# A change to a kernel

A Trainium2 kernel in raw Bass. Each change is traced through the code before it is run; then its result is given, and at the end why.

## The inputs

From the reference program:

~~~python
D_MODEL = 1024
BATCH = 1
SEQ = 256
DEPTH = 2
HEAD_DIM = 64
DIL_PAIRS = ((128, 1), (512, 4), (2048, 16))
N_DIL_GROUPS = len(DIL_PAIRS)
DIL_HEADS_PER_GROUP = 4
DIL_HEADS = N_DIL_GROUPS * DIL_HEADS_PER_GROUP
SB_HEADS = 4
DIL_WIDTH = DIL_HEADS * HEAD_DIM
SB_WIDTH = SB_HEADS * HEAD_DIM
DIL_OUT_WIDTH = DIL_HEADS_PER_GROUP * HEAD_DIM
N_BRANCHES = 2
IN_COLS = 3 * DIL_WIDTH + 3 * SB_WIDTH + N_BRANCHES * D_MODEL
D_FF = 2816
CONV_WIDTH = 3
ROPE_THETA = 500000.0
ROPE_DIM = HEAD_DIM // 4
Q_BLOCK = 128
NORM_EPS = 1e-5
MAX_POS_OFFSET = 4096
MASK_VALUE = -1e30
DEPTH_2 = 1
D_MIX = D_MODEL
GDN_WIDTH = D_MIX // 2
GDN_HEAD_DIM = 128
GDN_HEADS = GDN_WIDTH // GDN_HEAD_DIM
GDN_CHUNK = 64
LRU_WIDTH = D_MIX - GDN_WIDTH
LRU_BLOCKS = 8
LRU_BLOCK_DIM = LRU_WIDTH // LRU_BLOCKS
LRU_C = 8.0
CONV_WIDTH_2 = 4
D_FF_2 = 4 * D_MODEL
EPS = 1e-6
SPLIT_SIZES = (3 * GDN_WIDTH, GDN_WIDTH, GDN_HEADS, GDN_HEADS, LRU_WIDTH, LRU_WIDTH)
IN_COLS_2 = sum(SPLIT_SIZES)
def setup_inputs(seed=0):
    out = dict(first_inputs(seed))
    for name, value in second_inputs(seed + 1).items():
        if name != "x":
            out[name + "_2"] = value
    return out
def setup_inputs(seed=0):
    import zlib
    import numpy as np
    out = dict(_drawn_inputs(seed))
    spreads = {}
    factors = {'conv_b': 3.338,
     'norm_mix_w_2': 3.584,
     'gdn_norm_w_2': 18.183,
     'lru_conv_b_2': 10.263,
     'lru_gate_a_b_2': 200.0,
     'lru_gate_x_b_2': 64.0,
     'norm_mlp_w_2': 11.406,
     'final_norm_w_2': 21.888}
    for name, (base, spread) in spreads.items():
        noise = np.random.default_rng([zlib.crc32(name.encode()), seed]).standard_normal(out[name].shape)
        drawn = base * np.exp(spread * noise) if base else spread * noise
        out[name] = __import__('jax').numpy.asarray(drawn.astype(out[name].dtype))
    for name, factor in factors.items():
        out[name] = (out[name] * factor).astype(out[name].dtype)
    return out
~~~

## The kernel

This version passes the check below. Parts that the changes do not touch are left out, as marked.

~~~python
from contextlib import ExitStack
import numpy as np
import concourse.bass as bass
from concourse import mybir
F32 = mybir.dt.float32
F32R = mybir.dt.float32r
I32 = mybir.dt.int32
ACT = mybir.ActivationFunctionType
ALU = mybir.AluOpType
P = 128
T = 256
NB = T // P
D = 1024
KD = D // P
# ... lines 15 to 25 left out
FF_TILES = FF // P
# ... lines 27 to 30 left out
GH = 4
# ... lines 32 to 60 left out
RAWS = 1
IDLE_TURNS = 12
SLAB = 2048
# ... lines 64 to 70 left out
def constants():
# ... lines 72 to 101 left out
        elif lv < LEVELS - 1:
            inner = below[:HALF, :HALF][:, c[0, :HALF] // b % 2 == 0]
            parts[f"neg_level{lv}"] = -1.0 * np.concatenate([inner, inner])
    pick = np.zeros((P, 15))
    pick[:, 7] = 1.0
    parts["pick"] = pick
    at = 0
    for name, a in parts.items():
        CONST_COLS[name] = (at, a.shape[1])
# ... lines 111 to 117 stand in the diff
    at = 0
    def put(name, rows):
        nonlocal at
        cols.append(rows)
        PARAM_COLS[name] = at
        at += rows.shape[1]
    def tiles(v):
        return np.reshape(v, (-1, P)).T
    for l in range(DEPTH):
# ... lines 127 to 152 left out
class Slab:
    def __init__(self, n, stage, src, chunks, cols, index):
        self.n, self.stage, self.src, self.chunks, self.cols, self.index = n, stage, src, chunks, cols, index
# ... lines 156 to 158 left out
class Plan:
    def __init__(self, w):
        self.slabs = []
# ... lines 162 to 196 left out
        for half, r in (("lru", GH * P), ("gdn", 0)):
            for c in range(4):
                self.add((2, "out", half), w["w_out_2"][0][r:r + LT * P, 256 * c:256 * c + 256], "xs")
        for half, (f0, n) in enumerate(PARTS2):
# ... lines 201 to 212 left out
        for s in self.slabs:
            if s.tiles:
                s.freed = ("main_tile", s.tiles[-1] + 1)
            s.raw = s.n < RAWS
            if s.raw:
# ... lines 218 to 243 left out
    READERS = {"s": ["s_tile"], "rope": ["q_swap", "q_cos"], "v": ["v_tile"], "vd": ["v_tile"], "gate": ["gate_raw"], "pa": ["ya_gated"],
               "pb": ["yb_gated"], "x": ["x_tile"], "xs": ["x_tile"], "fa": ["a_tile"], "fb": ["h_tile"], "conv": ["c_conv", "c_silu"],
# ... lines 246 to 255 left out
                room = 1 if kind in self.ALONE else 2
            room -= 1
            self.at.append((len(self.banks) - 1, len(self.banks[-1])))
            self.banks[-1].append(t)
    def tile(self, slab, kind):
        slab.tiles.append(len(self.readers))
        self.kinds.append(kind)
        pairs = []
        for name in self.READERS[kind]:
# ... lines 265 to 270 stand in the diff
    def due(self, name, value):
        fresh = value > self.covered.get(name, 0)
        if fresh:
            self.covered[name] = value
        return fresh
    def next(self, name, k=1):
        self.taken[name] = self.taken.get(name, 0) + k
        return self.taken[name]
    def one(self, name):
        self.sent[name] = self.sent.get(name, 0) + 1
        return 1
SEMS = [
    "load_consts", "load_rest", "load_params", "load_half", "load_x0", "load_x1", "load_x2", "load_x3", "load_pos", "load_rows", "load_lru", "stored",
    "slab_in0", "slab_in1", "slab_in2",
    "split_hi", "split_lo", "pool_lo", "main_tile", "first_piece",
    "x_turned", "x_tile", "square", "sq_added", "xg_full", "xg_hi", "xg_lo", "stat_sum", "var", "rs_guess", "rstd", "rtok_sum", "rtok",
# ... lines 287 to 301 left out
def build(nc, w, consts_d, params_d, lru_d, out):
    plan = Plan(w)
    with ExitStack() as ctx:
        S = {n: ctx.enter_context(nc.semaphore(n)) for n in SEMS}
        def sb(name, cols, dt=F32):
            return ctx.enter_context(nc.sbuf_tensor("sb_" + name, [P, cols], dt))[:, :]
        xt = sb("xt", KD * T)
        xg_hi = sb("xg_hi", KD * T, F32R)
        xg_lo = sb("xg_lo", KD * T, F32R)
        hid_both = sb("hid_both", 2 * HID * T, F32R)
        cst = sb("consts", CONSTS.shape[1])
        par = sb("params", PARAM_COLS["cols"])
# ... lines 314 to 320 left out
        raw = sb("raw", SLOTS * SLAB)
        w_hi = sb("w_hi", SLOTS * SLAB, F32R)
        w_lo = sb("w_lo", SLOTS * SLAB, F32R)
        psum = ctx.enter_context(nc.psum_tensor("psum", [P, 8, 512], F32))
        def C(name, a=0, b=None):
            at, n = CONST_COLS[name]
            return cst[:, at + a:at + (n if b is None else b)]
        def col(name, i=0):
            c = PARAM_COLS[name] + i
            return par[:, c:c + 1]
# ... lines 331 to 338 left out
        def tl(buf, i, n=T):
            return buf[:, i * n:(i + 1) * n]
        cut = Carve()
        x_in = scratch[:, 0:NB * D]
        qk = cut(12 * T)
        s_t = cut(4 * T)
        v_tok = cut(NB * 1024)
        gates = cut(16 * T)
        prob = cut(2 * 768)
        pT = cut(2 * 768)
        sb_log = cut(2 * 384)
        rope_swap = gates[:, 0:2 * T]
        xg_full = gates[:, 4 * T:4 * T + KD * T]
        mixA, mixB, mix32 = prob[:, 0:2 * T], pT[:, 0:4 * T], prob[:, 2 * T:6 * T]
        cut = Carve()
        AB = cut(4 * (T + 2))
        y_conv, s_silu, s_scaled, h32 = cut(4 * T), cut(4 * T), cut(4 * T), cut(4 * T)
        cut = Carve()
        qkv = cut(12 * T)
        z_t, lru_x, lru_g = cut(4 * T), cut(4 * T), cut(4 * T)
        mats = cut(4096)
        attn = cut(1024)
        v_tk = cut(1024)
        norm_rows = cut(1024)
        state = cut(512)
        cbuf = cut(4 * (T + 3))
# ... lines 365 to 378 left out
        def part(buf, s):
            i = s.n % SLOTS
            return buf[:, i * SLAB:i * SLAB + s.chunks * s.cols]
# ... lines 382 to 386 left out
        def turned(m):
            return psum[:, BANK_SC + m % 4, 0:T]
# ... lines 389 to 396 left out
        def xg_parts(i):
            return tl(xg_hi, i), tl(xg_lo, i)
        def hid_parts(first=0):
            return lambda i: (hid_hi(first + i), hid_lo(first + i))
        def by_chunk(buf, s):
            return part(buf, s).rearrange("p (k c) -> p k c", k=s.chunks)
# ... lines 403 to 447 left out
        HALVES = (slice(0, HALF), slice(HALF, P))
# ... lines 449 to 451 left out
            return buf[:, b * T + h * HALF:b * T + (h + 1) * HALF]
        def pair(b):
            return BANK_SC + 2 * b, BANK_SC + 2 * b + 1
        block = ctx.enter_context(nc.Block())
        @block.sync
        def _(eng):
            q = Count()
            eng.dma_start(cst[:, 0:EARLY], consts_d[:, 0:EARLY]).then_inc(S["load_consts"], 16)
            def load_x(n):
# ... lines 461 to 475 stand in the diff
                        eng.wait_ge(S[name], value)
                eng.dma_start(by_chunk(raw, s), s.src.rearrange("(k p) c -> p k c", p=P))\
# ... lines 478 to 484 stand in the diff
                    eng.dma_start(l_w, lru_d).then_inc(S["load_lru"], 16)
                if s.stage == (2, "up", 0) and s.index == 3:
                    if q.due("x_tile", KD + 24 * DEPTH + 2 * KD):
                        eng.wait_ge(S["x_tile"], KD + 24 * DEPTH + 2 * KD)
                    if q.due("hid_lo", LO_BEFORE_MLP):
                        eng.wait_ge(S["hid_lo"], LO_BEFORE_MLP)
                    eng.dma_start(gain_rows, w["final_norm_w_2"].unsqueeze(0).to_broadcast([P, D]))\
                        .then_inc(S["load_rows"], 16)
            for b, half in ((0, 1), (0, 0), (1, 1), (1, 0)):
                n = NB * b + half
                eng.wait_ge(S["y_tile" if half else "y_early"], b + 1)
                eng.dma_start(out[0, b * P:(b + 1) * P, half * 512:(half + 1) * 512],
                              tl(y_out, n, 512)).then_inc(S["stored"], 16)
            eng.wait_ge(S["stored"], 16 * len(Y_ORDER))
        @block.tensor
        def _(pe):
            q = Count()
            def mul(ps, lhsT, rhs, start=True, stop=True):
                return nc.tensor.matmul(ps, lhsT, rhs, start=start, stop=stop, skip_group_check=True)
            def sides(s, t, j):
                c = slice(j * P, j * P + P)
                ps = main_bank(t)[0:s.cols, :] if s.kind == "ba" else main_bank(t)
                return ps, c, lambda a: by_parity(a)[:, j, :] if s.kind == "vd" else a[:, c]
            def main_tile(s, t, j, act, base, k0=0, first=True, last=True, middle=None, chunks=None):
# ... lines 509 to 515 stand in the diff
                    if ahead:
                        for j, t in enumerate(s.tiles):
                            low_tile(s, t, j, act, chunks=chunks)
                if ahead:
                    return
                for j, t in enumerate(s.tiles):
                    low_tile(s, t, j, act)
                    between(2 * s.index + j)
            def high_tile(s, t, j, act, base, k0=0, first=True, middle=None, chunks=None):
                chunks = chunks or range(s.chunks)
                bank, half = plan.at[t]
                if first and chunks[0] == 0 and half == 0 and bank >= RING:
                    for before in plan.banks[bank - RING]:
# ... lines 529 to 536 stand in the diff
                    if q.due(act[1], base + k0 + k + 1):
                        pe.wait_ge(S[act[1]], base + k0 + k + 1)
                    if middle and k == 3 * s.chunks // 4:
                        middle()
                    starts = first and k == 0
                    if plan.kinds[t] in plan.WIDE:
                        mul(whole_bank(t), hi[:, k, c], hid_pair(act[2] + k0 + k), starts, False)
                        continue
                    ah, al = act[0](k0 + k)
                    if s.kind in ("v", "vd"):
# ... lines 547 to 552 left out
            def low_tile(s, t, j, act, k0=0, last=True, chunks=None):
                chunks = chunks or range(s.chunks)
                name, value = s.low
                if s.halved and j == 0:
                    value -= 1
                if q.due(name, value):
                    pe.wait_ge(S[name], value)
                lo = by_chunk(w_lo, s)
                ps, c, mine = sides(s, t, j)
                for k in chunks:
                    ends = last and k == s.chunks - 1
# ... lines 564 to 571 left out
                if last and chunks[-1] == s.chunks - 1:
# ... lines 573 to 577 left out
                    between(2 * s.index + j)
            def down(stage, base, n):
                for s in plan.stages[stage]:
                    last = s.index % 2 == 1
                    tiles = s.tiles if last else plan.slabs[s.n + 1].tiles
                    for j, t in enumerate(tiles):
                        mm = main_tile(s, t, j, hid, base, 0 if not last else n // 2, not last, last)
                    if not last:
                        mm.then_inc(S["first_piece"], 1)
# ... lines 587 to 592 stand in the diff
                if q.due("rstd", n):
                    pe.wait_ge(S["rstd"], n)
                for b in range(NB):
                    mm = mul(psum[:, BANK_T + 1, 384 + b:385 + b], RSTD[0:1, b * P:b * P + P], C("ones", 0, 1)[0:1, :])
                if parts:
                    for b in range(NB):
                        mm = mul(psum[:, BANK_T + 1, 386 + b:387 + b], by_parity(RSTD)[0:1, b, :],
                                 C("ones", 0, 1)[0:1, :])
                mm.then_inc(S["rtok_sum"], 1)
            xg = (xg_parts, "xg_lo", 0)
            hid = (hid_parts(), "hid_lo", 0)
            xg_base = hid_base = 0
            if q.due("load_consts", 16):
                pe.wait_ge(S["load_consts"], 16)
            for _ in range(IDLE_TURNS):
# ... lines 608 to 616 stand in the diff
                    t = s.tiles[j]
                    mm = mul(main_bank(t), by_chunk(raw, s)[:, k, j * P:j * P + P], tl(xg_full, k),
# ... lines 619 to 634 stand in the diff
                def sb_a(pair):
                    if q.due("load_rest", 16):
                        pe.wait_ge(S["load_rest"], 16)
                    if q.due("s_tile", 4 * (l + 1)):
                        pe.wait_ge(S["s_tile"], 4 * (l + 1))
                    if q.due("sb_min", 4 * l + 2 * pair):
                        pe.wait_ge(S["sb_min"], 4 * l + 2 * pair)
                    qs, ks = tl(s_t, pair), tl(s_t, 2 + pair)
                    for h in (2 * pair, 2 * pair + 1):
# ... lines 644 to 712 left out
                for s in plan.stages[(l, "in")]:
# ... lines 714 to 733 left out
                    if s.raw:
# ... lines 735 to 788 left out
            def norm_sums(first, src, read):
                if q.due(*read):
                    pe.wait_ge(S[read[0]], read[1])
                for c in range(4):
                    if q.due("e_square", first + c + 1):
                        pe.wait_ge(S["e_square"], first + c + 1)
# ... lines 795 to 925 left out
            for s in plan.stages[(2, "in")]:
# ... lines 927 to 980 left out
                if s.kind == "ba":
                    for chunks in (range(0, KD - 3), range(KD - 3, KD)):
                        main_tile(s, s.tiles[0], 0, xg, xg_base, chunks=chunks)
# ... lines 984 to 987 left out
            def residual():
                if q.due("x_tile", X_TOTAL):
                    pe.wait_ge(S["x_tile"], X_TOTAL)
                for n, (b, half) in enumerate(Y_ORDER):
                    for i in range(4):
                        nc.tensor.matmul(psum[:, Y_BANKS[n], i * P:i * P + P], tl(xt, 4 * half + i)[:, b * P:b * P + P],
                                         C("ident"), start=i == 0, stop=False, is_transpose=True, skip_group_check=True)
            def by_token(s, b):
                name, value = s.low
                if q.due(name, value):
                    pe.wait_ge(S[name], value)
                hi, lo = by_chunk(w_hi, s), by_chunk(w_lo, s)
                tokens = slice(b * P, b * P + P)
                for half in range(2):
                    c = slice(512 * half, 512 * half + 512)
# ... lines 1003 to 1014 left out
            for s in plan.stages[(2, "out", "lru")]:
                if s.index == 0:
                    for chunks in (range(0, 2), range(2, LT)):
                        for j, t in enumerate(s.tiles):
                            main_tile(s, t, j, (hid_parts(GH), "hid_lo", GH), hid_base, chunks=chunks)
# ... lines 1020 to 1048 left out
        def _(act):
# ... lines 1050 to 1053 left out
            def f(out_, in_, func, **kw):
                return nc.scalar.activation(out_, in_, func, **kw)
            def split(n):
                if n >= len(plan.slabs):
                    return
                s = plan.slabs[n]
                assert not s.raw
                if q.due(f"slab_in{n % SLOTS}", 16 * (n // SLOTS + 1)):
                    act.wait_ge(S[f"slab_in{n % SLOTS}"], 16 * (n // SLOTS + 1))
                if n >= SLOTS:
                    name, value = plan.slabs[n - SLOTS].freed
                    if q.due(name, value):
                        act.wait_ge(S[name], value)
                f(part(w_hi, s), part(raw, s), ACT.Copy).then_inc(S["split_hi"], 1)
# ... lines 1068 to 1072 left out
            def square_room(m, kinds=1, n=0):
                adds, sums = kinds * (KD - 1), kinds
                if m == 0:
                    if q.due("sq_added", q.taken.get("sq_added", 0)):
                        act.wait_ge(S["sq_added"], q.taken["sq_added"])
                    if q.due("stat_sum", q.taken.get("stat_sum", 0)):
                        act.wait_ge(S["stat_sum"], q.taken["stat_sum"])
                    if n == kinds - 1:
                        q.next("sq_added", adds)
                        q.next("stat_sum", sums)
                if m >= 2:
                    if q.due("sq_added", q.taken["sq_added"] - adds + kinds * (max(m - 2, 1) - 1) + n + 1):
                        act.wait_ge(S["sq_added"], q.taken["sq_added"] - adds + kinds * (max(m - 2, 1) - 1) + n + 1)
            def prep(m, gain, square_gain=None):
                act.wait_ge(S["x_tile"], q.next("x_tile"))
                if square_gain:
                    f(tl(xg_hi, m), tl(xt, m), ACT.Copy, scale=gain(m)).then_inc(S["xg_hi"], 1)
                for n in range(2 if square_gain else 1):
                    square_room(m, 2 if square_gain else 1, n)
                    kw = {} if n == 0 else {"scale": square_gain(m)}
                    f(tl(sq, 2 * n + m % 2), tl(xt, m), ACT.Square, **kw).then_inc(S["square"], 1)
                if not square_gain:
                    f(tl(xg_hi, m), tl(xt, m), ACT.Copy, scale=gain(m)).then_inc(S["xg_hi"], 1)
            def guess():
                act.preload_act_table_set(LOGEXP)
                act.wait_ge(S["var"], q.next("var"))
                f(GUESS, VAR, ACT.Ln).then_inc(S["act_step"], q.one("act_step"))
                act.wait_ge(S["act_step"], q.sent["act_step"])
                f(GUESS, GUESS, ACT.Exp, scale=-0.5).then_inc(S["rs_guess"], 1)
            def hid_high(i, src):
# ... lines 1103 to 1124 stand in the diff
            split(2)
            for l in range(DEPTH):
                guess()
                slabs = plan.stages[(l, "in")]
                for s in slabs:
                    tick = s.index - TICK0
                    def sb_tick(h):
                        if q.due("sb_z", 4 * l + h + 1):
                            act.wait_ge(S["sb_z"], 4 * l + h + 1)
# ... lines 1134 to 1138 left out
                        f(log, log, ACT.Exp, scale=-1.0).then_inc(S["act_step"], q.one("act_step"))
# ... lines 1140 to 1145 left out
                    def dil_turned(u):
                        if q.due("dil_turned", 8 * l + u + 1):
                            act.wait_ge(S["dil_turned"], 8 * l + u + 1)
                        f(pT_of(u), psum[:, BANK_T + u % 2, :], ACT.Copy).then_inc(S["dil_pT"], 1)
                    def dil_exp(u):
                        if q.due("dil_masked", 8 * l + u + 1):
                            act.wait_ge(S["dil_masked"], 8 * l + u + 1)
                        f(prob_of(u), prob_of(u), ACT.Exp, scale=-1.0,
                                 bias=dil_bias[:, u:u + 1], accum_out=dil_den[:, u:u + 1]).then_inc(S["dil_exp"], 1)
                    def take(s):
                        if s.kind in ("v", "vd"):
                            first = 0 if s.kind == "v" else NB
                            for j, t in enumerate(s.tiles):
# ... lines 1159 to 1163 left out
                                f(tl(v_tok, j, 1024)[:, v0:v0 + T], main_bank(t), ACT.Copy,
                                  scale=rtok[:, first + j:first + j + 1]).then_inc(S["v_tile"], 1)
# ... lines 1166 to 1184 left out
                    if tick <= 0:
                        take(s)
                        split(s.n + SLOTS)
                        if l == 0 and s.index == 1:
# ... lines 1189 to 1191 left out
                            f(COS, SINR, ACT.Sin, scale=0.5).then_inc(S["sine"], 1)
# ... lines 1193 to 1199 left out
                for i in range(2):
                    f(by_parity(hid_hi(10 + i)), parted(tl(psum[:, BANK_O, :], i)), ACT.Copy).then_inc(S["hid_hi"], 1)
                sbr, sa = plan.stages[(l, "proj")]
                for n, (kind, m) in enumerate(PROJ_ORDER):
# ... lines 1204 to 1206 left out
                    f(tl(gates, i), tl(gates, i), ACT.Sigmoid, bias=col(f"b_gate{l}", i)).then_inc(S["gate"], 1)
# ... lines 1208 to 1216 left out
                for s in plan.stages[(l, "out")]:
                    for j in range(2):
                        prep(2 * s.index + j, lambda m: col(f"norm_ffn{l}", m))
                    split_behind(s, 4)
                guess()
                for half, (f0, n) in enumerate(PARTS1):
                    for s in plan.stages[(l, "up", half)]:
# ... lines 1224 to 1226 left out
                        for j in range(2):
                            i = f0 + s.index // 2 * 2 + j
                            r = i % 4
                            if s.kind == "fa":
# ... lines 1231 to 1233 left out
                                f(tl(y_conv, r), tl(AB, r, T + 2)[:, 2:], ACT.Identity,
                                         scale=col(f"conv_w{l}", 2 * FF_TILES + i), bias=col(f"conv_b{l}", i))\
# ... lines 1236 to 1249 left out
                    for s in plan.stages[(l, "down", half)]:
                        if s.index == 7 and half == len(PARTS1) - 1:
                            split(s.n - 1 + SLOTS)
                        if s.index % 2 == 1:
                            for j in range(2):
                                m = s.index // 2 * 2 + j
                                if half < len(PARTS1) - 1:
                                    act.wait_ge(S["x_tile"], q.next("x_tile"))
                                elif l < DEPTH - 1:
                                    prep(m, lambda m: col(f"norm_mix{l + 1}", m))
                                else:
                                    prep(m, lambda m: gfg2[:, m:m + 1], lambda m: col("norm_final", m))
# ... lines 1262 to 1266 left out
            def soft_log(dst, src):
                f(dst, src, ACT.Abs).then_inc(S["act_step"], q.one("act_step"))
                act.wait_ge(S["act_step"], q.sent["act_step"])
                f(dst, dst, ACT.Exp, scale=-1.0).then_inc(S["act_step"], q.one("act_step"))
# ... lines 1271 to 1277 left out
            def row_guess():
# ... lines 1279 to 1281 left out
                f(N_GUESS, N_GUESS, ACT.Exp, scale=-0.5).then_inc(S["e_guess"], 1)
            last_level = 2 * (LEVELS - 1)
            def gates_of(i):
                if q.due("l_logits", i + 1):
                    act.wait_ge(S["l_logits"], i + 1)
                for n in range(2):
                    t = 2 * (i % 2) + n
                    f(tl(l_i if i // 2 else l_r, t), psum[:, BANK_O, n * T:n * T + T], ACT.Sigmoid,
                      bias=col("gate_x_b" if i // 2 else "gate_a_b", t)).then_inc(S["l_gates"], q.one("l_gates"))
            def v_token(b):
# ... lines 1292 to 1295 left out
                for h in range(GH):
                    ins = f(tl(v_tk, GH * b + h, P), psum[:, BANK_O, h * P:h * P + P], ACT.Copy,
                            scale=k_norm[:, GH * b + h:GH * b + h + 1])
                ins.then_inc(S["e_vtok"], 1)
            def new_values(b, dst):
# ... lines 1301 to 1304 left out
                for h in range(GH):
                    ins = f(tl(dst, h, P), psum[:, BANK_SC, h * P:h * P + P], ACT.Copy,
                            scale=k_gain[:, GH * b + h:GH * b + h + 1])
                ins.then_inc(S["e_new"], 1)
            def turned_x(lv):
                for b in range(NB):
# ... lines 1311 to 1314 left out
                    if lv == LEVELS - 1:
                        f(whole[HALVES[0], :, HALVES[1]], turned_[HALVES[0]], ACT.Copy).then_inc(S["e_xt"], 1)
                    elif lv == LEVELS - 2:
                        f(whole[HALVES[0], :, HALVES[0]], turned_[HALVES[0]], ACT.Copy)
                        f(whole[HALVES[1], :, HALVES[1]], turned_[HALVES[1]], ACT.Copy).then_inc(S["e_xt"], 1)
                    else:
                        f(tl(XC, b), psum[:, pair(b)[1], 0:T], ACT.Copy).then_inc(S["e_xt"], 1)
            def tap(s):
                act.wait_ge(S["c_tile"], q.next("c_tile", 2))
                for j, t in enumerate(s.tiles):
                    c = s.conv + j
                    lru = c >= 12
                    f(main_bank(t), tl(cbuf, c % 4, T + 3)[:, 3:],
                      ACT.Identity, scale=col("lru_conv", 3 * LT + c - 12) if lru else col("gdn_conv", 36 + c),
                      bias=col("lru_conv_b", c - 12) if lru else zero_col).then_inc(S["c_tap"], 1)
# ... lines 1330 to 1335 left out
            for s in plan.stages[(2, "in")]:
                n = s.index
                if n == 0:
                    split(s.n + SLOTS)
                    f(rate, par[:, PARAM_COLS["A_log"]:PARAM_COLS["A_log"] + GH], ACT.Exp).then_inc(S["e_rate"], 1)
                    soft_log(l_log, par[:, PARAM_COLS["a_param"]:PARAM_COLS["a_param"] + LT]).then_inc(S["l_log"], 1)
                if n == 1:
                    if q.due("ba_tile", 1):
                        act.wait_ge(S["ba_tile"], 1)
                    f(beta.rearrange("p (b c) -> p b c", b=NB), ba_v[:, :, 0:4], ACT.Exp, scale=-1.0).then_inc(S["e_beta"], 1)
# ... lines 1346 to 1371 left out
                if n == 4:
                    for b in range(NB):
                        if q.due("d_x0", b + 1):
                            act.wait_ge(S["d_x0"], b + 1)
                        f(tl(XX, b), psum[:, pair(b)[0], 0:T], ACT.Copy).then_inc(S["e_x"], 1)
# ... lines 1377 to 1379 left out
                if n == 5:
# ... lines 1381 to 1385 left out
                    f(k_guess, k_guess, ACT.Exp, scale=-0.5).then_inc(S["e_kguess"], 1)
# ... lines 1387 to 1391 left out
                    f(GUESS, GUESS, ACT.Exp, scale=-0.5).then_inc(S["rs_guess"], 1)
# ... lines 1393 to 1424 left out
                if n == 10:
# ... lines 1426 to 1432 left out
                    for t in range(LT):
                        f(l_a[t], tl(l_r, t), ACT.Exp, scale=l_rate[:, t:t + 1]).then_inc(S["l_decay"], q.one("l_decay"))
                    if q.due("d_state", 1):
                        act.wait_ge(S["d_state"], 1)
                    f(state, psum[:, BANK_SC + 1, :], ACT.Copy).then_inc(S["e_state"], 1)
                    if q.due("d_xt", last_level):
                        act.wait_ge(S["d_xt"], last_level)
                    for t in range(LT):
                        f(tl(l_t, t), tl(l_r, t), ACT.Tanh, scale=l_rate[:, t:t + 1]).then_inc(S["l_tanh"], q.one("l_tanh"))
# ... lines 1442 to 1446 left out
                if n == 11:
# ... lines 1448 to 1456 left out
                    f(l_scan, l_scan, ACT.Tanh, scale=GELU_C).then_inc(S["l_gelu"], 1)
                    if q.due("l_minus", 1):
                        act.wait_ge(S["l_minus"], 1)
                    f(l_t, l_t, ACT.Sqrt, scale=-1.0).then_inc(S["l_root"], 1)
# ... lines 1461 to 1483 left out
            q.next("x_tile", KD)
            for s in plan.stages[(2, "out", "gdn")]:
                if s.index == 1:
                    split(s.n + SLOTS)
                for j in range(2):
                    prep(2 * s.index + j, lambda m: col("norm_mlp", m))
# ... lines 1490 to 1492 left out
            for half, (f0, n) in enumerate(PARTS2):
# ... lines 1494 to 1499 left out
                for s in plan.stages[(2, "down", half)]:
                    if s.index % 2 == 1 and half < LAST:
                        for j in range(2):
                            act.wait_ge(S["x_tile"], q.next("x_tile"))
                    split(s.n + SLOTS)
            act.preload_act_table_set(LOGEXP)
            for b in range(NB):
                for half in range(2):
                    act.wait_ge(S["y_sum"], NB * b + half + 1)
                    f(tl(sq, half, 512), psum[:, Y_BANKS[NB * b + half], :], ACT.Square, scale=D ** -0.5,
# ... lines 1510 to 1513 left out
                f(Y_GUESS[:, b:b + 1], Y_GUESS[:, b:b + 1], ACT.Exp, scale=-0.5).then_inc(S["y_guess"], 1)
                act.wait_ge(S["y_gained"], b + 1)
                act.wait_ge(S["y_rs"], b + 1)
                f(tl(y_out, NB * b, 512), tl(y_out, NB * b, 512), ACT.Copy, scale=Y_RS[:, b:b + 1]).then_inc(S["y_early"], 1)
        @block.vector
        def _(dve):
            q = Count()
            v = nc.vector
            def stt(out_, a, scalar, b, op0, op1):
                return v.scalar_tensor_tensor(out=out_, in0=a, scalar=scalar, in1=b, op0=op0, op1=op1)
            def split(n):
# ... lines 1525 to 1532 stand in the diff
                        c = slice(j * P, j * P + P)
                        v.tensor_tensor(lo[:, :, c], whole[:, :, c], hi[:, :, c].bitcast(F32), ALU.subtract)\
                            .then_inc(S["split_lo"], 1)
                    return
                v.tensor_tensor(part(w_lo, s), part(raw, s), part(w_hi, s).bitcast(F32), ALU.subtract)\
                    .then_inc(S["split_lo"], 1)
            def x_low(m, gain):
                dve.wait_ge(S["xg_hi"], q.next("xg_hi"))
                stt(tl(xg_lo, m), tl(xt, m), gain(m), tl(xg_hi, m).bitcast(F32), ALU.mult, ALU.subtract)\
                    .then_inc(S["xg_lo"], 1)
            def x_add(m, t):
                if q.due("main_tile", paired(t)):
                    dve.wait_ge(S["main_tile"], paired(t))
                if plan.kinds[t] == "xs":
                    v.tensor_tensor(tl(xt, m), tl(xt, m), main_bank(t), ALU.add).then_inc(S["x_tile"], 1)
                    return
                bank = whole_bank(t)
                v.tensor_tensor(tl(xt, m), tl(xt, m), bank[:, 0:T], ALU.add).then_inc(S["dve_step"], q.one("dve_step"))
                dve.wait_ge(S["dve_step"], q.sent["dve_step"])
                v.tensor_tensor(tl(xt, m), tl(xt, m), bank[:, T:2 * T], ALU.add).then_inc(S["x_tile"], 1)
# ... lines 1553 to 1595 left out
            def hid_low(i, src):
                dve.wait_ge(S["hid_hi"], q.next("hid_hi"))
                v.tensor_tensor(hid_lo(i), src, hid_hi(i).bitcast(F32), ALU.subtract).then_inc(S["hid_lo"], 1)
            def angles():
                if q.due("load_pos", 16):
                    dve.wait_ge(S["load_pos"], 16)
                if q.due("load_rest", 16):
                    dve.wait_ge(S["load_rest"], 16)
# ... lines 1604 to 1610 left out
                v.tensor_scalar(SIN, SIN, ROUND, None, ALU.subtract).then_inc(S["dve_step"], q.one("dve_step"))
# ... lines 1612 to 1616 left out
            def cosine():
                if q.due("sine", 2):
                    dve.wait_ge(S["sine"], 2)
                v.tensor_tensor(COS, COS, COS, ALU.mult).then_inc(S["dve_step"], q.one("dve_step"))
                dve.wait_ge(S["dve_step"], q.sent["dve_step"])
                v.tensor_scalar(COS, COS, -2.0, 1.0, ALU.mult, ALU.add).then_inc(S["dve_step"], q.one("dve_step"))
                dve.wait_ge(S["dve_step"], q.sent["dve_step"])
            def add_square(m):
                dve.wait_ge(S["square"], m + 1)
# ... lines 1626 to 1646 stand in the diff
                .then_inc(S["dve_step"], q.one("dve_step"))
            stats = 1
            for l in range(DEPTH):
                def sb_loss(h):
                    if q.due("sb_log", 4 * l + h + 1):
                        dve.wait_ge(S["sb_log"], 4 * l + h + 1)
                    loss = loss_of(h)
                    stt(loss, psum[:, BANK_SC + h % 2, 0:384], 0.0, log_of(h), ALU.max, ALU.add)\
                        .then_inc(S["dve_step"], q.one("dve_step"))
# ... lines 1656 to 1742 left out
                for i in range(2):
                    dve.wait_ge(S["hid_hi"], q.next("hid_hi"))
                    v.tensor_tensor(by_parity(hid_lo(10 + i)), parted(tl(psum[:, BANK_O, :], i)),
                                    by_parity(hid_hi(10 + i).bitcast(F32)), ALU.subtract).then_inc(S["hid_lo"], 1)
# ... lines 1747 to 1767 left out
                x_stage(plan.stages[(l, "out")], lambda m: col(f"norm_ffn{l}", m))
# ... lines 1769 to 1772 left out
                for half, (f0, n) in enumerate(PARTS1):
                    for s in plan.stages[(l, "up", half)]:
# ... lines 1775 to 1792 left out
                        for j in range(2):
                            i = f0 + s.index // 2 * 2 + j
                            r = i % 4
                            if s.kind == "fa":
                                dve.wait_ge(S["a_tap"], q.next("a_tap"))
                                dve.wait_ge(S["dve_step"], q.sent["dve_step"])
                                for tap in (1, 0):
                                    ins = stt(tl(y_conv, r), tl(AB, r, T + 2)[:, tap:tap + T],
                                              col(f"conv_w{l}", tap * FF_TILES + i), tl(y_conv, r), ALU.mult, ALU.add)
# ... lines 1802 to 1812 left out
                    if last:
                        gain = (lambda m: col(f"norm_mix{l + 1}", m)) if l < DEPTH - 1 else (lambda m: gfg2[:, m:m + 1])
# ... lines 1815 to 1849 left out
            def convolve(s):
                dve.wait_ge(S["c_tap"], q.next("c_tap", 2))
                for j, t in enumerate(s.tiles):
# ... lines 1853 to 1856 left out
                    for tap in (2, 1, 0):
                        g = col("lru_conv", tap * LT + c - 12) if lru else col("gdn_conv", tap * 12 + c)
# ... lines 1859 to 1910 left out
            def unit_rate():
                if q.due("l_log", 1):
                    dve.wait_ge(S["l_log"], 1)
                ap = par[:, PARAM_COLS["a_param"]:PARAM_COLS["a_param"] + LT]
# ... lines 1915 to 1919 left out
            def differences():
# ... lines 1921 to 1926 left out
                v.tensor_tensor(edec.unsqueeze(2), heads(psum[:, pair(0)[1], :])[:, :, P - 1:P], cum[:, 0:4].unsqueeze(2),
                                ALU.subtract).then_inc(S["e_last"], 1)
                for b in range(NB):
                    if b and q.due("e_erow", 1):
                        dve.wait_ge(S["e_erow"], 1)
                    for h in range(GH):
                        ins = stt(mat(MM, b, h), psum[:, pair(b)[1], h * P:h * P + P], cum[:, 4 * b + h:4 * b + h + 1],
                                  C("sb_mask", 0, P), ALU.subtract, ALU.add)
# ... lines 1935 to 2011 left out
            def final_gain(first, count):
                for m in range(first, first + count):
                    stt(tl(xt, m), tl(xt, m), col("norm_final", m), RSTD2, ALU.mult, ALU.mult)\
# ... lines 2015 to 2049 left out
            for s in slabs:
# ... lines 2051 to 2054 left out
                if n == 1:
# ... lines 2056 to 2059 left out
                    v.tensor_tensor(shift.rearrange("p (b c) -> p b c", b=NB), ba_v[:, :, 4:8],
                                    par[:, PARAM_COLS["dt_bias"]:PARAM_COLS["dt_bias"] + GH].unsqueeze(1)
# ... lines 2062 to 2137 left out
            for s in slabs:
# ... lines 2139 to 2142 left out
                if n == 0:
# ... lines 2144 to 2148 left out
                    for h in range(GH):
                        stt(tl(z_t, h), psum[:, BANK_T + h // 2, (h % 2) * T:(h % 2) * T + T], col("gdn_norm"), tl(z_t, h),
# ... lines 2151 to 2164 left out
            x_stage(plan.stages[(2, "out", "gdn")], lambda m: col("norm_mlp", m), x_first=True)
# ... lines 2166 to 2187 left out
            for b in range(NB):
                one = slice(b, b + 1)
# ... lines 2190 to 2195 left out
                dve.wait_ge(S["y_guess"], b + 1)
                newton(Y_VAR[:, one], Y_GUESS[:, one], Y_TMP[:, one], Y_RS[:, one], "y_rs")
                dve.wait_ge(S["y_rs"], q.sent["y_rs"])
                stt(tl(y_out, n + 1, 512), psum[:, Y_BANKS[n + 1], :], Y_RS[:, one], tl(gain_rows, 1, 512),
                    ALU.mult, ALU.mult).then_inc(S["y_tile"], 1)
        @block.gpsimd
        def _(pool):
            q = Count()
            g = nc.gpsimd
# ... lines 2205 to 2212 stand in the diff
                before, sums = q.taken.get("square", 0), q.taken.get("stat_sum", 0)
                q.next("square", KD * kinds)
                q.next("stat_sum", kinds)
                if q.due("stat_sum", sums):
                    pool.wait_ge(S["stat_sum"], sums)
                for m in range(1, KD):
                    for n in range(kinds):
                        pool.wait_ge(S["square"], before + kinds * m + n + 1)
                        if m > 1:
                            pool.wait_ge(S["sq_added"], q.sent["sq_added"] - kinds + 1)
                        g.tensor_tensor(SUMS[n], tl(sq, 2 * n) if m == 1 else SUMS[n], tl(sq, 2 * n + m % 2), ALU.add)\
                            .then_inc(S["sq_added"], q.one("sq_added"))
            q.next("square", KD)
            q.next("stat_sum")
            q.sent["sq_added"] = KD - 1
# ... lines 2228 to 2296 left out
~~~

## The check

Each version is built for the chip and then run in the instruction-level simulator with its race detector on. The run must end, and the outputs must be finite and agree with the reference within bounds. A version can fail by a data race, a semaphore race, a deadlock, NaN or inf, wrong values, a read of memory that it has not written, or a refusal by the build. The simulator fills memory that was never written with NaN and refuses most reads of bytes that still belong to an earlier tile. The race detector takes semaphore waits and drains, with what follows from them, as order. Queue order serves between TensorE's matmuls and transposes, except in the row-tile case below; on another engine it does not order a compute instruction's write after an earlier compute instruction's read, whatever the distance. It also counts as data races, when nothing orders them, two engines on one PSUM bank and 32-partition quadrant, reads included; two matmuls from different row tiles of one tiling mode into one bank and quadrant; and two Pool instructions in which different Q7 cores both read or both write the same 16 partitions, the cores being counted from each operand's start partition. A wait on an engine's compute instruction covers its earlier compute instructions. Most reads of SBUF or PSUM bytes last written under another tensor's name are refused, padding included.

## Change 1, to the kernel above

~~~diff
--- before.py
+++ after.py
@@ -111,7 +111,8 @@
         at += a.shape[1]
     return np.concatenate([a.astype(np.float32) for a in parts.values()], axis=1)
 CONSTS = constants()
-EARLY = 2 * P
+EARLY = P
+ONES = 2 * P
 PARAM_COLS = {}
 def params(a):
     cols = []
@@ -265,6 +266,8 @@
             self.counts[name] = self.counts.get(name, KD if name == "x_tile" else 0) + 1
             pairs.append((name, self.counts[name]))
         self.readers.append(pairs)
+def split_count(n):
+    return n - RAWS + 2
 class Count:
     def __init__(self):
         self.covered, self.taken, self.sent = {}, {}, {}
@@ -461,15 +464,17 @@
                 cols = slice(n * 2 * P, (n + 1) * 2 * P)
                 eng.dma_start(x_in.rearrange("p (b d) -> p b d", b=NB)[:, :, cols],
                               w["x"][0].rearrange("(b p) d -> p b d", p=P)[:, :, cols]).then_inc(S[f"load_x{n}"], 16)
-            load_x(0)
-            eng.dma_start(par, params_d).then_inc(S["load_params"], 16)
-            for n in range(1, 4):
-                load_x(n)
-            s = plan.slabs[0]
-            for name, chunks in (("load_half", slice(0, KD // 2)), ("slab_in0", slice(KD // 2, KD))):
+            def load_chunks(s, chunks, name):
                 eng.dma_start(by_chunk(raw, s)[:, chunks, :], s.src.rearrange("(k p) c -> p k c", p=P)[:, chunks, :])\
                     .then_inc(S[name], 16)
-            for s in plan.slabs[1:]:
+            eng.dma_start(par[:, 0:KD], params_d[:, 0:KD]).then_inc(S["load_x0"], 16)
+            for n in range(4):
+                load_x(n)
+                load_chunks(plan.slabs[0], slice(2 * n, 2 * n + 2), f"load_x{n}" if n else "slab_in0")
+            load_chunks(plan.slabs[1], slice(0, KD // 2), "load_half")
+            load_chunks(plan.slabs[1], slice(KD // 2, KD), "slab_in1")
+            eng.dma_start(cst[:, EARLY:ONES], consts_d[:, EARLY:ONES]).then_inc(S["load_consts"], 16)
+            for s in plan.slabs[2:]:
                 if s.n >= SLOTS:
                     name, value = plan.slabs[s.n - SLOTS].low
                     if q.due(name, value):
@@ -478,7 +483,8 @@
                     .then_inc(S[f"slab_in{s.n % SLOTS}"], 16)
                 if s.n == 2:
                     eng.dma_start(COS.bitcast(I32), w["positions"].to_broadcast([P, T])).then_inc(S["load_pos"], 16)
-                    eng.dma_start(cst[:, EARLY:], consts_d[:, EARLY:]).then_inc(S["load_rest"], 16)
+                    eng.dma_start(cst[:, ONES:], consts_d[:, ONES:]).then_inc(S["load_rest"], 16)
+                    eng.dma_start(par[:, KD:], params_d[:, KD:]).then_inc(S["load_params"], 16)
                 if s.stage == (2, "in") and s.index == 3:
                     if q.due("q_tile", 12 * DEPTH):
                         eng.wait_ge(S["q_tile"], 12 * DEPTH)
@@ -509,7 +515,8 @@
                 high_tile(s, t, j, act, base, k0, first, middle, chunks)
                 return low_tile(s, t, j, act, k0, last, chunks)
             def opening(s, act, base, between, ahead=False):
-                first, rest = range(0, KD - 3), range(KD - 3, KD)
+                cut = KD // 2 if s.n == RAWS else KD - 3
+                first, rest = range(0, cut), range(cut, KD)
                 for chunks in (first, rest):
                     for j, t in enumerate(s.tiles):
                         high_tile(s, t, j, act, base, chunks=chunks)
@@ -529,8 +536,9 @@
                         for name, value in plan.readers[before]:
                             if q.due(name, value):
                                 pe.wait_ge(S[name], value)
-                if q.due("split_hi", s.n + 1 - RAWS):
-                    pe.wait_ge(S["split_hi"], s.n + 1 - RAWS)
+                half = s.n == RAWS and chunks[-1] < KD // 2
+                if q.due("split_hi", split_count(s.n) - half):
+                    pe.wait_ge(S["split_hi"], split_count(s.n) - half)
                 hi = by_chunk(w_hi, s)
                 ps, c, mine = sides(s, t, j)
                 for k in chunks:
@@ -587,6 +595,8 @@
             def stat(two=False):
                 kinds = 2 if two else 1
                 pe.wait_ge(S["sq_added"], q.next("sq_added", (KD - 1) * kinds))
+                if q.due("load_consts", 32):
+                    pe.wait_ge(S["load_consts"], 32)
                 for n in range(kinds):
                     mul(psum[:, BANK_T + n, 0:T], C("ones"), SUMS[n]).then_inc(S["stat_sum"], 1)
             def token_factor(n, parts=False):
@@ -608,9 +618,9 @@
                 nc.tensor.transpose(psum[:, BANK_O, 0:P], C("ident"), C("ident"))
             xv = x_in.rearrange("p (b d) -> p b d", b=NB)
             def raw_chunk(s, k, tiles):
-                name = "load_half" if k < KD // 2 else "slab_in0"
-                if q.due(name, 16):
-                    pe.wait_ge(S[name], 16)
+                name, value = (f"load_x{k // 2}", 32) if k > 1 else ("slab_in0", 16)
+                if q.due(name, value):
+                    pe.wait_ge(S[name], value)
                 if q.due("xg_full", k + 1):
                     pe.wait_ge(S["xg_full"], k + 1)
                 for j in tiles:
@@ -619,16 +629,20 @@
                              k == 0 and plan.at[t][1] == 0, k == KD - 1)
                     if k == KD - 1:
                         mm.then_inc(S["main_tile"], 1)
-            for m in range(KD):
-                if q.due(f"load_x{m // 2}", 16):
-                    pe.wait_ge(S[f"load_x{m // 2}"], 16)
+            def turn_in(m):
+                if q.due(f"load_x{m // 2}", 32):
+                    pe.wait_ge(S[f"load_x{m // 2}"], 32)
                 if q.due("x_tile", m - 3):
                     pe.wait_ge(S["x_tile"], m - 3)
                 for b in range(NB):
                     mm = nc.tensor.transpose(turned(m)[:, b * P:b * P + P], xv[:, b, m * P:m * P + P], C("ident"))
                 mm.then_inc(S["x_turned"], 1)
-            for k in range(KD):
-                raw_chunk(plan.slabs[0], k, (0, 1))
+            for m in range(KD + 2):
+                if m < KD:
+                    turn_in(m)
+                if m >= 2 and m % 2 == 1:
+                    raw_chunk(plan.slabs[0], m - 3, (0, 1))
+                    raw_chunk(plan.slabs[0], m - 2, (0, 1))
             for l in range(DEPTH):
                 def half_of(h):
                     return slice(HEAD * (h % 2), HEAD * (h % 2) + HEAD)
@@ -1103,22 +1117,32 @@
                 f(hid_hi(i), src, ACT.Copy).then_inc(S["hid_hi"], 1)
             def first_square(m):
                 f(tl(sq, m % 4), tl(xt, m), ACT.Square).then_inc(S["square"], 1)
+            def split_part(s, chunks):
+                return f(by_chunk(w_hi, s)[:, chunks, :], by_chunk(raw, s)[:, chunks, :], ACT.Copy)
             act.preload_act_table_set(LOGEXP)
+            if q.due("load_x0", 32):
+                act.wait_ge(S["load_x0"], 32)
+            for m in range(0, KD, 2):
+                for i in (m, m + 1):
+                    if q.due("x_tile", i + 1):
+                        act.wait_ge(S["x_tile"], i + 1)
+                    f(tl(xg_full, i), tl(xt, i), ACT.Copy, scale=col("norm_mix0", i))\
+                        .then_inc(S["xg_full"], q.one("xg_full"))
+                for i in (m, m + 1):
+                    act.wait_ge(S["xg_full"], i + 1)
+                    f(tl(xg_hi, i), tl(xg_full, i), ACT.Copy).then_inc(S["xg_hi"], 1)
+            if q.due("load_half", 16):
+                act.wait_ge(S["load_half"], 16)
+            split_part(plan.slabs[RAWS], slice(0, KD // 2)).then_inc(S["split_hi"], 1)
+            if q.due("slab_in1", 16):
+                act.wait_ge(S["slab_in1"], 16)
+            split_part(plan.slabs[RAWS], slice(KD // 2, KD)).then_inc(S["split_hi"], 1)
+            for m in range(KD):
+                if m >= 4:
+                    act.wait_ge(S["sq_added"], max(m - 4, 1))
+                first_square(m)
             if q.due("load_params", 16):
                 act.wait_ge(S["load_params"], 16)
-            for m in range(KD):
-                if q.due("x_tile", m + 1):
-                    act.wait_ge(S["x_tile"], m + 1)
-                f(tl(xg_full, m), tl(xt, m), ACT.Copy, scale=col("norm_mix0", m)).then_inc(S["xg_full"], q.one("xg_full"))
-            for m in range(KD):
-                act.wait_ge(S["xg_full"], m + 1)
-                f(tl(xg_hi, m), tl(xg_full, m), ACT.Copy).then_inc(S["xg_hi"], 1)
-            for m in range(4):
-                first_square(m)
-            split(1)
-            for m in range(4, KD):
-                act.wait_ge(S["sq_added"], max(m - 4, 1))
-                first_square(m)
             q.next("x_tile", KD)
             q.next("sq_added", KD - 1)
             q.next("stat_sum")
@@ -1525,8 +1549,8 @@
                 if n >= len(plan.slabs) or plan.slabs[n].low[0] != "split_lo":
                     return
                 s = plan.slabs[n]
-                if q.due("split_hi", n + 1 - RAWS):
-                    dve.wait_ge(S["split_hi"], n + 1 - RAWS)
+                if q.due("split_hi", split_count(n)):
+                    dve.wait_ge(S["split_hi"], split_count(n))
                 if s.halved:
                     hi, lo, whole = by_chunk(w_hi, s), by_chunk(w_lo, s), by_chunk(raw, s)
                     for j in range(2):
@@ -1626,21 +1650,21 @@
                 if m > 1:
                     dve.wait_ge(S["sq_added"], m - 1)
                 v.tensor_tensor(SUMS[0], tl(sq, 0) if m == 1 else SUMS[0], tl(sq, m % 4), ALU.add).then_inc(S["sq_added"], 1)
+            for m in range(KD + 2):
+                if m < KD:
+                    if q.due("x_turned", m + 1):
+                        dve.wait_ge(S["x_turned"], m + 1)
+                    v.tensor_copy(tl(xt, m), turned(m)).then_inc(S["x_tile"], 1)
+                if m >= 2:
+                    dve.wait_ge(S["xg_hi"], q.next("xg_hi"))
+                    v.tensor_tensor(tl(xg_lo, m - 2), tl(xg_full, m - 2), tl(xg_hi, m - 2).bitcast(F32), ALU.subtract)\
+                        .then_inc(S["xg_lo"], 1)
+            split(1)
+            for m in range(1, KD):
+                add_square(m)
+            split(2)
             if q.due("load_params", 16):
                 dve.wait_ge(S["load_params"], 16)
-            for m in range(KD):
-                if q.due("x_turned", m + 1):
-                    dve.wait_ge(S["x_turned"], m + 1)
-                v.tensor_copy(tl(xt, m), turned(m)).then_inc(S["x_tile"], 1)
-            for m in range(KD):
-                dve.wait_ge(S["xg_hi"], q.next("xg_hi"))
-                v.tensor_tensor(tl(xg_lo, m), tl(xg_full, m), tl(xg_hi, m).bitcast(F32), ALU.subtract).then_inc(S["xg_lo"], 1)
-            for m in range(1, 4):
-                add_square(m)
-            split(1)
-            for m in range(4, KD):
-                add_square(m)
-            split(2)
             v.memset(zero_col, 0.0).then_inc(S["dve_step"], q.one("dve_step"))
             v.tensor_tensor(gfg2, par[:, PARAM_COLS["norm_final"]:PARAM_COLS["norm_final"] + KD],
                             par[:, PARAM_COLS["norm_mix2"]:PARAM_COLS["norm_mix2"] + KD], ALU.mult)\
@@ -2205,8 +2229,8 @@
             def split(stage, first=0, end=None):
                 for s in plan.stages[stage][first:end]:
                     if s.low[0] == "pool_lo":
-                        if q.due("split_hi", s.n + 1 - RAWS):
-                            pool.wait_ge(S["split_hi"], s.n + 1 - RAWS)
+                        if q.due("split_hi", split_count(s.n)):
+                            pool.wait_ge(S["split_hi"], split_count(s.n))
                         g.tensor_tensor(part(w_lo, s), part(raw, s), part(w_hi, s).bitcast(F32), ALU.subtract)\
                             .then_inc(S["pool_lo"], 1)
             def add_squares(kinds=1):
~~~

### Trace

1. The diff in order.
- `EARLY` falls from 2P to P, and `ONES = 2 * P` is new; both are column bounds in `cst`.
- `split_count(n)` = n - RAWS + 2 gives the new `split_hi` targets.
- Sync: `par[:, 0:KD]` increments `load_x0`. Slab 0 is loaded in four chunk pairs on `slab_in0` and `load_x1..3`. Slab 1 is loaded in halves on `load_half` and `slab_in1`. `cst[:, EARLY:ONES]` increments `load_consts`. The rest of `cst` and `par` follows slab 2.
- PE: `opening` cuts at KD//2 for slab 1, `high_tile` takes a half count, `stat` waits for `load_consts` 32, `raw_chunk` uses new names, and transposes alternate with raw chunks.
- ACT: `xg_full` and `xg_hi` in pairs, slab 1 split in halves, then the squares; the `load_params` wait moves later.
- DVE: the x copies alternate with `xg_lo`, then split(1), add_square 1..7, split(2), and `load_params` before `gfg2`.
- DVE and Pool splits use `split_count`.

2. Sync's semaphore totals. `load_x0` gets 16 (par head) + 16 (x) = 32, and its waits, in `turn_in(0)` and on ACT, ask for 32. `load_x1..3` get 16 (x) + 16 (slab 0 chunks) = 32, and their waits ask for 32. Only the full total meets such a wait, so it covers both transfers however their increments mix. `slab_in0` gets 16 from chunks 0 and 1, and PE asks for 16. Its next increment comes from slab 3, which is issued only after slab 0's `low` value. `load_half` gets 16 and ACT asks for 16. `slab_in1` gets 16, and slab 4 adds more only after slab 1's `low`. These close.

3. `load_consts`. Sync's first instruction is `eng.dma_start(cst[:, 0:EARLY], ...).then_inc(S["load_consts"], 16)`. After it come the par head, four x pieces, four slab 0 pieces and two slab 1 halves, then `eng.dma_start(cst[:, EARLY:ONES], ...).then_inc(S["load_consts"], 16)`. Is there a wait between the two? The replaced lines hold only `dma_start` calls, direct or inside `load_x` and `load_chunks`; the first `wait_ge` on Sync is in the loop over `plan.slabs[2:]`, for `s.n >= SLOTS`. Nothing makes the second issue wait for the first to complete, or for PE to pass its wait.

4. The readers of that semaphore. PE keeps `if q.due("load_consts", 16): pe.wait_ge(S["load_consts"], 16)` before the idle transposes, which read `C("ident")`. `stat` adds a wait for 32. The 32 is a total and is sound. The 16 is partial, because both transfers can be in flight while PE stands at it. The Trainium skill's page "DMA: Bandwidth & Descriptors" states that a DMA's 16 are separate +1 writes from engines that finish independently, and that two DMAs in flight on one semaphore can fill each other's count. For example, 15 from the first and 1 from the second give 16 while one share of `ident` has not landed. Ten or so transfers lie between the two issues, but that page also says completion is not FIFO per issuing engine, so distance is no order. The wait at 16 can thus be met by different increments. In the old code `load_consts` had one DMA, so this exposure is new.

5. Does anything else order the second constants DMA after PE's wait? A Sync wait on a PE product such as `x_turned` or `main_tile` before it would do so, and no wait is there. The suspicion stands.

6. The start-up chain, for deadlock. PE at m=0..3 transposes with x_tile targets -3..0. At m=3 it then runs raw chunks 0 and 1, which need `xg_full` 1 and 2. ACT makes those from x_tile 1 and 2, which DVE copies at m=0 and 1. DVE at m=2 copies tile 2 and then waits for `xg_hi` 1. ACT's first pair needs only x_tile 2, so it advances. At m=5 PE needs x_tile 2 for the transpose and `xg_full` 4 for chunk 3. DVE's tile 3 comes after `xg_lo` 0, which needs `xg_hi` 1. At m=9 chunks 6 and 7 need `xg_full` 8, hence x_tile 8, and transpose 7 was issued at m=7. DVE at m=9 waits for `xg_hi` 8, after all its copies. No cycle.

7. Turned banks: transpose m writes bank `BANK_SC + m % 4` after x_tile m-3, meaning tile m-4 was copied, which was that bank's last reader. Raw matmuls go to `main_bank`, interleaved on the same queue.

8. Split counts with RAWS = 1. Slab 1 gives `split_hi` 1 for chunks 0..3 and 2 for 4..7. The first opening range ends at chunk 3, so `half` is true and the target is 2 - 1 = 1; the rest asks for 2. ACT's `split(2)` makes 3, and `split_count(2)` = 3. DVE split(1) waits for 2, and ACT waited on both load semaphores before producing it. Consistent.

9. Squares. ACT writes squares 0..3 freely. Square 4 overwrites sq slot 0 after `sq_added` 1, which read slots 0 and 1. Square 5 (slot 1) also waits for 1, square 6 for 2, and square 7 (slot 3) for 3, whose add read slot 3. DVE's adds come after split(1), which needs `split_hi` 2, already made by ACT before its squares. No cycle.

10. Late parameters. ACT's early scale reads `col("norm_mix0", i)` and is covered by `load_x0` 32 if that vector holds columns 0..7; the `put` lines are left out. `gfg2` follows DVE's `load_params` wait. `C("ones")` in `stat` follows 32. Which constants occupy columns 0..P and P..2P is also left out.

11. The weighing: counts, banks and progress hold on the printed lines. The one fault is the wait for 16 on `load_consts` with a second unordered increment of 16 on the same semaphore. It is a property of the program, present on every schedule, and met at PE's first wait. The forecast is that the race detector reports a semaphore race there.

Verdict before the run: it fails with a semaphore race (chance of passing: 6 in 100).

### Result

The version failed with a semaphore race.

~~~text
SemaphoreRace: SP (I-64) increments semaphore 100:load_consts from 16 to 32 and is not ordered after PE (I-452)'s wait for it >= 16, which can be met by SP (I-52) (incremented it to 16) and also by this update: on hardware the wait may pass after either.
~~~

## Trying a fix

Steps 3 to 5 found this fault. SP (I-52) is the `cst[:, 0:EARLY]` DMA and SP (I-64) the `cst[:, EARLY:ONES]` one; PE (I-452) is the wait for `load_consts` 16. The second DMA needs another semaphore: `load_half`, whose readers can wait for both transfers, 32.

~~~diff
--- before.py
+++ after.py
@@ -474,5 +474,5 @@
             load_chunks(plan.slabs[1], slice(0, KD // 2), "load_half")
             load_chunks(plan.slabs[1], slice(KD // 2, KD), "slab_in1")
-            eng.dma_start(cst[:, EARLY:ONES], consts_d[:, EARLY:ONES]).then_inc(S["load_consts"], 16)
+            eng.dma_start(cst[:, EARLY:ONES], consts_d[:, EARLY:ONES]).then_inc(S["load_half"], 16)
             for s in plan.slabs[2:]:
                 if s.n >= SLOTS:
@@ -596,6 +596,6 @@
                 kinds = 2 if two else 1
                 pe.wait_ge(S["sq_added"], q.next("sq_added", (KD - 1) * kinds))
-                if q.due("load_consts", 32):
-                    pe.wait_ge(S["load_consts"], 32)
+                if q.due("load_half", 32):
+                    pe.wait_ge(S["load_half"], 32)
                 for n in range(kinds):
                     mul(psum[:, BANK_T + n, 0:T], C("ones"), SUMS[n]).then_inc(S["stat_sum"], 1)
@@ -1132,6 +1132,6 @@
                     act.wait_ge(S["xg_full"], i + 1)
                     f(tl(xg_hi, i), tl(xg_full, i), ACT.Copy).then_inc(S["xg_hi"], 1)
-            if q.due("load_half", 16):
-                act.wait_ge(S["load_half"], 16)
+            if q.due("load_half", 32):
+                act.wait_ge(S["load_half"], 32)
             split_part(plan.slabs[RAWS], slice(0, KD // 2)).then_inc(S["split_hi"], 1)
             if q.due("slab_in1", 16):
~~~

`load_consts` again receives one increment of 16. `load_half` receives 32 in all, and both its readers, ACT before the first half split and PE in `stat`, wait for 32, so no partial count remains. Sync issues both transfers without a wait, so no cycle arises, and no semaphore is added. The risk is a fault hidden behind the race: a stale `split_hi` target, or constants or parameters lying in other columns than assumed, on left-out lines. Chance of passing: 86 in 100.

The patched version stopped with an error in the simulator.

~~~text
RuntimeError: I-515: start=False matmul into psum where no matmul of this kernel has set or cleared has_written, so whether it accumulates depends on what an earlier kernel left behind; that is only well-defined onto zeroed PSUM (memset it first, or use start=True)
~~~

### A second try, on top of the first

The run shows the first fault gone; another one that it hid now shows. I-515 is a matmul with start=False into a bank not yet written. In `high_tile`, `bank, half = plan.at[t]` gives the tile's place in its bank, and the change then assigns `half = s.n == RAWS and chunks[-1] < KD // 2`. `raw_chunk` starts only where `plan.at[t][1] == 0`; the left-out matmul lines after `starts = first and k == 0` likely test `half` likewise. Slab 1's first range has `half` True, so its tile 2, likely a bank's first, no longer starts its bank. For later slabs `half` is False, so a second tile would start again and clear the first one's bits. The repair must keep the place intact: the count gets the name `value`, free after the readers' loop. No printed line repeats the slip.

~~~diff
--- before.py
+++ after.py
@@ -537,7 +537,7 @@
                             if q.due(name, value):
                                 pe.wait_ge(S[name], value)
-                half = s.n == RAWS and chunks[-1] < KD // 2
-                if q.due("split_hi", split_count(s.n) - half):
-                    pe.wait_ge(S["split_hi"], split_count(s.n) - half)
+                value = split_count(s.n) - (s.n == RAWS and chunks[-1] < KD // 2)
+                if q.due("split_hi", value):
+                    pe.wait_ge(S["split_hi"], value)
                 hi = by_chunk(w_hi, s)
                 ps, c, mine = sides(s, t, j)
~~~

`half` now keeps the value from `plan.at[t]` up to the matmuls, so start flags are those of the passing kernel, while the `split_hi` targets stay 1 and 2 for slab 1 and n + 1 after it. Reusing `value` is safe unless a left-out line of `high_tile` reads the old one. What remains is a third fault that the stop hid, such as a column assumption or a race later in the start-up; that risk is moderate. Chance of passing: 87 in 100.

The patched version passed the check.

The pass bears out both causes in the simulator; nothing was run on a chip. The last patch cures the overwritten name and keeps the halved split. What the left-out matmul lines read was a guess that the pass supports. The first patch cures the race with more order than needed: ACT's first split waits for `cst[:, EARLY:ONES]`, which it does not read and which is issued after slab 1's second half. A semaphore of its own would avoid that order. The first try's "needs another semaphore" is too strict: PE's first wait could instead have asked `load_consts` for 32, again with more order than needed.

## Why change 1 failed

The rule, from the message: a wait must not be satisfiable by two increments when the later one is ordered neither after the wait nor after the increments that the wait counted. Before the change `load_consts` had one DMA, so 16 was its full count.

The second fault has its own rule. Where two tiles share a bank and quadrant and both are still accumulating, the first matmul there must start it, unless the region was zeroed first or its `has_written` bits are already clear. The other tile must not start it again while the first still accumulates. The place read from `plan.at[t]` therefore has to live until the start flags are formed. Before the change nothing printed reassigned it in `high_tile`.

A chip is exposed to the race too. The Trainium skill, "DMA: Bandwidth & Descriptors", says the 16 counts come from engines finishing independently, and that two in-flight DMAs sharing a semaphore can fill each other's count. PE could then read `C("ident")` before all of it has landed. The eleven transfers between do not order the two; this was not run on a chip.

The trace in hindsight. The forecast was right about the race. Steps 3 to 5 decided it, and they hold. Step 8 missed that its `half` overwrites the place taken from `plan.at[t]`, so its "Consistent" holds for the split counts alone, and step 11's "The one fault" is false: the second run stopped on that name. Step 3's list counts to eleven transfers between the two, which fits step 4's "Ten or so".

At least two closings rest on left-out lines: step 2 on slab 0's and slab 1's `low` values, and step 10 on the column order of `params` and of the constants. The patched version keeps `par[:, 0:KD]`, the column bounds `EARLY` and `ONES`, the `load_x0` waits for 32, the interleaved start-up and the split counts. Its pass supports these closings for the simulator. None of this is settled for the chip.

To carry over. When a load is cut in two and both parts increment one semaphore, check every wait for the first part's count. The second DMA's increment must be ordered after that wait or after the first DMA's increments; otherwise such a wait must ask for the total, or the second part needs another semaphore. When a change assigns a local name, check whether the function already holds a value under it that later lines read.
